# A change to a kernel

A Trainium2 kernel in Tile. Each change is traced through the code before it is run; then its result is given, and at the end why.

## The inputs

From the reference program:

~~~python
D_MODEL = 1024
BATCH = 1
SEQ = 256
DEPTH = 2
GRID_W = 64
CTX_LEN = 256
N_EVEN = (DEPTH + 1) // 2
N_ODD = DEPTH // 2
H_A = 4
DK_A = 128
DV_A = 128
H_B = 4
DK_B = 64
DV_B = 128
CONV_W = 3
CHUNK = 32
MIX_W = H_A * DV_A + H_B * DV_B
N_HEADS_C = 8
N_KV_C = 2
GROUP_C = N_HEADS_C // N_KV_C
HEAD_DIM = 128
AXIS_DIM = HEAD_DIM // 2
Q_BLOCK = 128
ROPE_THETA = 10000.0
D_QKV_C = (N_HEADS_C + 2 * N_KV_C) * HEAD_DIM
D_FF = ((8 * D_MODEL // 3 + 255) // 256) * 256
AB_SPLIT = (H_A * DK_A, H_A * DV_A, H_A * DV_A, H_A * DK_A, H_A * DK_A,
            2 * H_B * DK_B, H_B * DV_B, H_B * DV_B, 4 * H_B)
D_AB_IN = sum(AB_SPLIT)
CHUNK_2 = 64
N_MIXERS = 2
N_CONV_LAYERS = (DEPTH + 1) // 2
N_GDN_LAYERS = DEPTH // 2
CONV_WIDTH = 3
GDN_HEADS = 8
GDN_HEAD_DIM = D_MODEL // GDN_HEADS
GDN_QK_DIM = GDN_HEADS * GDN_HEAD_DIM
GDN_V_DIM = GDN_HEADS * GDN_HEAD_DIM
GDN_CONV_WIDTH = 4
GDN_IN_DIM = 2 * GDN_QK_DIM + 2 * GDN_V_DIM + 2 * GDN_HEADS
N_GROUPS = 8
TOP_K = 2
def setup_inputs(seed=0):
    out = dict(first_inputs(seed))
    for name, value in second_inputs(seed + 1).items():
        if name != "x":
            out[name + "_2"] = value
    return out
def setup_inputs(seed=0):
    import zlib
    import numpy as np
    out = dict(_drawn_inputs(seed))
    spreads = {}
    factors = {'hgrn_lb': 3.114,
     'ab_out_g': 4.707,
     'attn_qk_g': 8.0,
     'gdn_norm_w_2': 32.196,
     'moe_group_b_2': 4.625,
     'moe_expert_b_2': 13.532}
    for name, (base, spread) in spreads.items():
        noise = np.random.default_rng([zlib.crc32(name.encode()), seed]).standard_normal(out[name].shape)
        drawn = base * np.exp(spread * noise) if base else spread * noise
        out[name] = __import__('jax').numpy.asarray(drawn.astype(out[name].dtype))
    for name, factor in factors.items():
        out[name] = (out[name] * factor).astype(out[name].dtype)
    return out
~~~

## The kernel

This version passes the check below. Parts that the changes do not touch are left out, as marked.

~~~python
import math
from contextlib import ExitStack
import numpy as np
import concourse.bass as bass
import concourse.tile as tile
from concourse import mybir
from concourse._compat import with_exitstack
FT = mybir.dt.float32
BF = mybir.dt.bfloat16
FR = mybir.dt.float32r
I32 = mybir.dt.int32
AF = mybir.ActivationFunctionType
OP = mybir.AluOpType
AX = mybir.AxisListType
PSUM = bass.MemoryType.PSUM
D = 1024
KD = 8
DFF = 2816
NCH = DFF // 128
EPS = 1e-6
CTX, LAT = 0, 1
def bc(ap, axis, n):
    a = ap.unsqueeze(axis)
    shape = list(a.shape)
    shape[axis] = n
    return a.to_broadcast(shape)
def rev(ap):
    return ap.rearrange("p (s t) -> p s t", s=2)[:, :, ::-1]
def seq(ap):
    return ap.rearrange("p (s t) -> p s t", s=2)
class Net:
    NR2 = 6
    def __init__(self, ctx, tc, P):
        self.ctx, self.tc, self.nc, self.P = ctx, tc, tc.nc, P
        nc = self.nc
        self.flip = 0
        self.const = ctx.enter_context(tc.tile_pool(name="const", bufs=1))
        self.wk = ctx.enter_context(tc.tile_pool(name="wk", bufs=2))
        self.ps = ctx.enter_context(tc.tile_pool(name="ps", bufs=1, space=PSUM))
        self.ring = None
        self.Xl = self.const.tile([128, 2, 1024], FT, name="Xl")
        self.X = [self.Xl[:, 0, :], self.Xl[:, 1, :]]
        self.set_banks(A=(0, 1, 2, 3), B=(0, 1, 2, 3), Y=(4, 5, 6, 7), F=(4, 5, 6, 7))
        self.setup()
    def pool(self, st, name, bufs=1):
        return st.enter_context(self.tc.tile_pool(name=name, bufs=bufs, reuse_waits="tile"))
    def bank(self, group, shape, dt=FT):
        banks = self.banks[group]
        i = banks.pop(0)
        banks.append(i)
        return self.ps.tile(list(shape), dt, name=f"b{i}", tag=f"b{i}", bufs=1)
    def set_banks(self, **groups):
        self.banks = {k: list(v) for k, v in groups.items()}
    def A(self, shape=(128, 512), dt=FT):
        return self.bank("A", shape, dt)
    def B(self, shape=(128, 512), dt=FT):
        return self.bank("B", shape, dt)
    def Y(self, shape=(128, 512), dt=FT):
# ... lines 59 to 66 stand in the diff
    def open_hi(self, st, bufs=3):
        self.whi = self.pool(st, "whi", bufs)
    def wsplit(self, x):
        hl = [self.whi.tile([128, 1024], FR, name=n, tag=n) for n in ("whi", "wlo")]
        return self.split(x, *[t.rearrange("p (a b) -> p a b", a=x.shape[1]) for t in hl])
    def split(self, x, hi, lo):
        self.act(hi, x, AF.Copy)
        self.nc.vector.tensor_tensor(lo, x, hi.bitcast(FT), op=OP.subtract)
        return hi, lo
    def mm3(self, out, l, r, start=True, stop=True):
# ... lines 77 to 86 stand in the diff
                yield w[:, :, b:b + 256]
    def cols256(self, view, c0, n):
        for w in self.load_cols(view, c0, n):
            p = [self.wsplit(w[:, 4 * i:4 * i + 4]) for i in range(2)]
            yield lambda k, p=p: [v[:, k % 4] for v in p[k // 4]]
    def cols128(self, view, c0, n):
        for w in self.load_cols(view, c0, n):
            for i in range(2):
                p = self.wsplit(w[:, :, 128 * i:128 * i + 128])
                yield lambda k, p=p: [v[:, k] for v in p]
    def out_weights(self, view, nch):
        m = self.slab_n // 1024
        for a in range(0, nch, m):
            w = self.slab().rearrange("p (k n) -> p k n", k=m)
# ... lines 101 to 104 left out
    def dma(self, out, in_):
        self.nc.sync.dma_start(out=out, in_=in_)
    def mm(self, out, lhsT, rhs, start=True, stop=True, **kw):
        self.nc.tensor.matmul(out, lhsT, rhs, start=start, stop=stop, skip_group_check=True, **kw)
# ... lines 109 to 111 left out
    def act(self, out, in_, f, **kw):
        self.nc.scalar.activation(out, in_, f, **kw)
    def copy(self, out, in_):
        self.flip ^= 1
        if self.flip:
            self.act(out, in_, AF.Copy)
        else:
            self.nc.vector.tensor_copy(out, in_)
# ... lines 120 to 125 left out
    def tt(self, out, a, b, op, eng=None):
        (eng or self.nc.vector).tensor_tensor(out, a, b, op=op)
    def stt(self, out, in0, s, in1, op0, op1, **kw):
        self.nc.vector.scalar_tensor_tensor(out, in0, s, in1, op0=op0, op1=op1, **kw)
# ... lines 130 to 135 left out
    def setup(self):
        nc, P, c = self.nc, self.P, self.const
# ... lines 138 to 147 left out
        self.ones = c.tile([128, 128], FT, name="ones")
# ... lines 149 to 166 left out
    def silu_cols(self, conds, name):
        nc = self.nc
        cs = self.const.tile([128, 8, 32], FT, name=name)
        nc.vector.memset(cs, 0.0)
        for i, cvec in enumerate(conds):
            t = self.col8(self.wk, cvec, f"cvec{i}")
            s = self.wk.tile([128, 8], FT, name="csig", tag="csig")
            self.act(s, t, AF.Sigmoid)
            nc.vector.tensor_mul(cs[:, :, i], s, t)
        return cs
    def ada_new(self, name, nc_, b):
        t = self.const.tile([128, nc_, 6, 8], FT, name=name)
        bt = self.const.tile([128, 6, 8], FT, name=name + "b")
        self.dma(bt, b.rearrange("(m p k) -> p m k", m=6, k=8))
        return t, bt
# ... lines 182 to 209 stand in the diff
        for kq in range(4):
            self.tr(pt[:, kq, :], row.rearrange("q (p k) -> q k p", k=4)[:, kq, :])
        ptv = pt.rearrange("p k (m g r) -> p m g k r", m=2, g=2)
        for cnd in range(ncond):
            nc.vector.tensor_tensor(
                a[:, cnd, m0:m0 + 2, :].rearrange("p m (g k) -> p m g k", g=2), ptv[:, :, :, :, cnd],
                bt[:, m0:m0 + 2, :].rearrange("p m (g k) -> p m g k", g=2), op=OP.add)
        yield
    def mod_cols(self, pool, adaT, g, which, cnd, name):
        t = pool.tile([128, 8], FT, name=name, tag=name)
        a = adaT[0]
        self.stt(t, a[:, cnd, which + 1, :], 1.0, g, OP.add, OP.mult)
        return t, a[:, cnd, which, :]
    def gate_bc(self, pool, adaT, g, which, cnd, name):
        nc = self.nc
        gc = self.wk.tile([128, 8], FT, name="gcol", tag="gcol")
        nc.vector.tensor_mul(gc, adaT[0][:, cnd, which, :], g)
        out = pool.tile([128, 1024], FT, name=name, tag=name)
        ov = out.rearrange("t (p k) -> t k p", k=8)
        for hf in range(2):
            dg = self.wk.tile([128, 4, 128], FT, name="diag", tag="diag", bufs=1)
            nc.vector.tensor_tensor(dg, bc(self.ident, 1, 4), bc(gc[:, 4 * hf:4 * hf + 4], 2, 128), op=OP.mult)
            p = self.A((128, 4, 128))
            self.mm(p.rearrange("p a b -> p (a b)"), self.ones, dg.rearrange("p a b -> p (a b)"))
            self.copy(ov[:, 4 * hf:4 * hf + 4, :], p)
        return out
    def norm_scale(self, x, xn):
        nc = self.nc
        ssq = self.wk.tile([128, 1], FT, name="ssq", tag="ssq", bufs=4)
        self.act(xn.rearrange("t k p -> t (k p)"), x, AF.Square, accum_out=ssq)
        rs = self.rstd(ssq, D)
        nc.vector.tensor_scalar(xn, x.rearrange("t (p k) -> t k p", k=8), rs[:, 0:1], None, op0=OP.mult)
# ... lines 242 to 248 stand in the diff
            for j in range(4):
                self.tr(p[:, j, :], xn[:, 4 * k4 + j, :])
            ks = slice(4 * k4, 4 * k4 + 4)
            if f32 is None:
                t = pool.tile([128, 4, 128], FT, name="nt", tag="nt", bufs=2)
            else:
                t = f32[:, ks, t0:t0 + 128]
            for j in range(4):
                k = 4 * k4 + j
                self.affine(t[:, j], p[:, j, :], A[:, k:k + 1], B[:, k:k + 1])
            if f32 is None:
                hi, lo = hT[0][:, ks, t0:t0 + 128], hT[1][:, ks, t0:t0 + 128]
                self.act(hi, t, AF.Copy)
                nc.vector.tensor_tensor(lo, t, hi.bitcast(FT), op=OP.subtract)
    def resid(self, X, b, y, gb):
# ... lines 264 to 268 left out
        s = self.wk.tile([128, 1], FT, name="ssum", tag="ssum", bufs=4)
        nc.vector.tensor_add(s, ssq[:, 0:1], ssq[:, 1:2])
        rs = self.rstd(s, D)
        for h in range(2):
            sl = slice(h * 512, (h + 1) * 512)
            self.stt(tmp[:, sl], y[h], rs[:, 0:1], gb[:, sl], OP.mult, OP.mult)
            nc.vector.tensor_add(X[b][:, sl], X[b][:, sl], tmp[:, sl])
    def new_hT(self, pool, T, name):
        return tuple(pool.tile([128, 8, T], FR, name=f"{name}{i}", tag=f"{name}{i}") for i in range(2))
    def proj_tok(self, out, hT, b, w):
        for k in range(KD):
            self.mm3(out, [h[:, k, b * 128:(b + 1) * 128] for h in hT], w(k), start=(k == 0), stop=(k == KD - 1))
# ... lines 281 to 287 stand in the diff
                self.mm3(ys[bi][h], [a[:, ch % 2, bi * 128:(bi + 1) * 128] for a in l],
                         [v[:, h * 512:(h + 1) * 512] for v in w], start=(ch == 0), stop=(ch == nch - 1))
        tail = []
        for ch, w in enumerate(self.out_weights(view, nch)):
            if ch % 2 == 0:
                l = lhs(ch // 2)
            if ch < nch - 2:
                for bi in range(len(blks)):
# ... lines 296 to 371 stand in the diff
        lf, F, on = self.log1p(pg_, e, [64, 512], "fg")
        self.stt(lf, x, 0.0, lf, OP.min, OP.subtract)
        nat = [(pl if i == 1 else pg_).tile([64, 512], FT, name=f"nat{i}") for i in range(3)]
        nc.gpsimd.memset(on, 1.0)
        nc.vector.tensor_tensor_scan(F, on, lf, 0.0, op0=OP.mult, op1=OP.add)
        u = ig
        nc.vector.tensor_sub(u, ig, F)
        M = x
        nc.vector.tensor_tensor_scan(M, on, u, 0.0, op0=OP.mult, op1=OP.max)
        em = e
# ... lines 382 to 393 stand in the diff
        qz = pl.tile([128, 4, 512], FT, name="qz")
        nc.gpsimd.memset(qz, 0.0)
        kT = pl.tile([128, 2, 512], FT, name="kTb")
        for c, wp in enumerate(self.cols128(w_in, 2560, 512)):
            p = self.A((128, 2, 256))
            for t in range(2):
                self.proj_feat(p[:, t], wp, hT, slice(256 * t, 256 * t + 256))
            sg_ = pc.tile([128, 512], FT, name="cvx", tag="cvx", bufs=2)
            y = pc.tile([128, 2, 256], FT, name="cvy", tag="cvy", bufs=2)
            w = lambda j: self.abc[:, j * 4 + c:j * 4 + c + 1]
            self.act(y, p, AF.Copy, scale=w(1))
            self.stt(y[:, :, 1:], p[:, :, :255], w(0), y[:, :, 1:], OP.mult, OP.add)
# ... lines 406 to 411 stand in the diff
                    self.stt(qz[r, 2 * c + hh, :], yf[r], 0.125, sg_[r], OP.mult, OP.mult)
            else:
                nc.vector.tensor_mul(kT[:, c - 2, :], yf, sg_)
        vb = pl.tile([128, 4, 4, 129], FT, name="vb")
        nc.gpsimd.memset(vb[:, :, :, 128:129], 1.0)
        for i, wp in enumerate(self.cols256(w_in, 3072, 512)):
            for b in range(4):
# ... lines 419 to 424 stand in the diff
               [(0, 0, 1), (0, 2, 4), (1, 0, 4), (2, 2, 3), (3, 2, 4)])
        for h in range(4):
            W = [pw.tile([128, 10, 128], FT, name=f"W{d}", tag="W") for d in range(2)]
            at = [{}, {}]
            for d in range(2):
                r = 32 * d + h
                pm = self.B()
                self.mm(pm, self.ident[:64, r:r + 1].to_broadcast([64, 128]), nat[1])
                n = 0
                for s, t0, t1 in use[d]:
                    m = t1 - t0
                    wv = W[d][:, n:n + m, :].rearrange("p a b -> p (a b)")
                    self.act(wv, pm[:, t0 * 128:t1 * 128], AF.Exp, scale=-1.0, bias=ucol[:, s, r:r + 1])
                    for t in range(t0, t1):
                        at[d][s, t] = n + t - t0
                        if t == s:
                            sgn = 1 if d == 0 else -1
                            nc.gpsimd.affine_select(W[d][:, n + t - t0, :], W[d][:, n + t - t0, :],
                                                    pattern=[[sgn, 128]], compare_op=OP.is_ge, fill=0.0,
                                                    base=0, channel_multiplier=-sgn)
# ... lines 445 to 455 left out
            for t in range(4):
                p = self.Y((128, 2, 256))
# ... lines 458 to 462 left out
                den = wk.tile([128, 2], FT, name="den", tag="den", bufs=4)
                self.act(den, p[:, :, 128], AF.Abs)
                nc.vector.tensor_tensor(den, den, ecol[:, t, h:64:32], op=OP.max)
                nc.vector.reciprocal(den, den)
                oo = o[:, t, 4 + h, :]
                nc.vector.tensor_scalar(oo, p[:, 0, 0:128], den[:, 0:1], None, op0=OP.mult)
# ... lines 469 to 486 stand in the diff
        self.set_banks(A=(0, 1), B=(2, 3), K=(4, 5), Y=(6, 7))
        pl = self.pool(st, "hg", 2)
        p1 = self.pool(st, "hg1")
# ... lines 490 to 519 left out
        for hp in range(2):
# ... lines 521 to 552 left out
    def hgrn_core(self, pl, h, d, pz, q, v, vm, am, po, lb, oml, rstf):
        nc = self.nc
        T = lambda nm, n=512: pl.tile([128, n], FT, name=nm, tag=nm)
# ... lines 556 to 558 left out
        lf, kk = T("lf"), T("kk")
        self.act(lf, pz, AF.Sigmoid)
        self.act(kk, pz, AF.Sigmoid, scale=-1.0)
        self.act(lf, lf, AF.Ln, scale=omc, bias=lbc)
        nc.gpsimd.tensor_scalar(kk, kk, omc, None, op0=OP.mult)
# ... lines 564 to 630 left out
        nc, P = self.nc, self.P
        pl = self.pool(st, "abo")
        self.set_banks(A=(0, 1, 2, 3), Y=(4, 5, 6, 7), F=(3,))
# ... lines 634 to 641 left out
        for i, c0 in enumerate((1024, 3584)):
# ... lines 643 to 666 left out
    def mixer_c(self, st, hT, X, gb):
        nc, P = self.nc, self.P
        pl = self.pool(st, "at")
        self.set_banks(A=(0, 1, 2), B=(3, 4, 5), Y=(6, 7))
        wv = P["attn_w_qkv"][0].rearrange("(p k) n -> p k n", k=8)
        cs = pl.tile([128, 2, 2, 64], FT, name="rope")
# ... lines 673 to 675 left out
        self.dma(qg, bass.AP(tensor=g_.tensor, offset=g_.offset, ap=[[0, 128], [128, 2], [1, 128]]))
# ... lines 677 to 732 left out
        for g in range(2):
            for b in range(2):
# ... lines 735 to 749 left out
                po = self.Y((128, 4, 128))
# ... lines 751 to 758 left out
        self.set_banks(A=(0, 1, 2, 3), Y=(4, 5, 6, 7), F=(0, 1, 2, 3))
        self.out_pass(P["attn_w_out"][0].rearrange("(k p) n -> p k n", p=128), 8,
                      lambda i: [t[:, 2 * i:2 * i + 2] for t in oT], (2, 3), X, gb)
    def dump(self, X):
        for b in range(4):
            self.dma(self.P["y"][b * 128:(b + 1) * 128, :], X[b])
    def block1(self):
        nc, P = self.nc, self.P
        stop = P.get("stop")
        with ExitStack() as st:
# ... lines 769 to 773 left out
            self.dma(Xc, P["ctx"][0].rearrange("(b t) d -> t b d", t=128))
            self.dma(self.Xl, P["x"][0].rearrange("(b t) d -> t b d", t=128))
            self.cs1 = self.silu_cols([P["c_ctx"], P["c"][0]], "cs1")
            self.ada1 = [self.ada_new(f"ada1_{l}", 2, P["ada_b"][l]) for l in range(2)]
# ... lines 778 to 792 stand in the diff
                    try:
                        next(fills[0])
                        begun[0] = True
                        n -= 1
                    except StopIteration:
# ... lines 798 to 844 stand in the diff
            s = width - 1 - k
            self.stt(y[:, s:], x[:, :256 - s], cols(k), y[:, s:], OP.mult, OP.add)
    def mixer_conv(self, st, hT, gb):
        nc, P = self.nc, self.P
        pl = self.pool(st, "cv", 2)
# ... lines 850 to 852 left out
        self.set_banks(A=(0, 1, 2, 3), Y=(4, 5, 6, 7))
        wv = P["conv_in_w_2"][0].rearrange("(p k) n -> p k n", k=8)
        mT = p1.tile([128, 8, 256], FT, name="mT")
        for s in range(4):
            ws = [self.cols128(wv, g * 1024 + s * 256, 256) for g in (1, 2, 0)]
            for c in range(2):
                wp = [next(w) for w in ws]
                ch = 2 * s + c
# ... lines 861 to 873 left out
    def out_proj(self, pl, aT, w, gb):
        def lhs(i):
            hl = [pl.tile([128, 2, 256], FR, name=f"a{j}", tag=f"a{j}") for j in range(2)]
            return self.split(aT[:, 2 * i:2 * i + 2, :], *hl)
        self.out_pass(w.rearrange("(k p) n -> p k n", p=128), 8, lhs, (0, 1), self.X, gb)
    def mixer_gdn(self, st, norm, gb):
        nc, P, wk = self.nc, self.P, self.wk
        p1 = self.pool(st, "gd1")
        ph = self.pool(st, "gdh")
        hT = self.new_hT(ph, 256, "hT")
        self.open_ring(st, 4096, 3)
        self.open_hi(st, 2)
        self.set_banks(A=(0, 1, 2, 3), B=(4, 5), Y=(6, 7))
# ... lines 887 to 889 left out
        wv = P["gdn_in_w_2"][0].rearrange("(p k) n -> p k n", k=8)
# ... lines 891 to 893 left out
        for i, nm in enumerate(("gdn_a_log_2", "gdn_dt_bias_2")):
# ... lines 895 to 899 left out
        ws = self.wsplit(wbx)
# ... lines 901 to 914 left out
        sp, _, _ = self.log1p(p1, e, [128, 2, 8], "sp")
# ... lines 916 to 923 left out
        pg = self.A((128, 2, 256))
# ... lines 925 to 990 left out
        pl = self.pool(sj, "gd", 2)
        self.set_banks(A=(0, 1, 2, 3, 4, 5), Y=(6, 7))
# ... lines 993 to 995 left out
        for hg in range(2):
# ... lines 997 to 1061 left out
            for c in range(2):
                col = lambda t, h4: t[:, c * 8 + 4 * hg + h4:c * 8 + 4 * hg + h4 + 1]
                R = vb[:, :, c, :]
# ... lines 1065 to 1080 left out
                po = self.Y((128, 4, 128))
# ... lines 1082 to 1099 left out
        self.set_banks(A=(0, 1, 2, 3), Y=(4, 5, 6, 7))
        self.out_proj(self.pool(st, "gdo", 2), oT, P["gdn_out_w_2"][0], gb)
    def first_max(self, v, n, nm):
        nc, pl = self.nc, self.rt
        m = pl.tile([128, 2], FT, name=nm + "m")
        nc.vector.reduce_max(m, v, axis=AX.X)
        eq = pl.tile([128, 2, n], FT, name=nm + "e")
        nc.vector.tensor_tensor(eq, v, bc(m, 2, n), op=OP.is_equal)
        nc.vector.tensor_tensor(eq, eq, bc(self.desc, 1, 2), op=OP.mult)
        t = pl.tile([128, 2], FT, name=nm + "t")
        nc.vector.reduce_max(t, eq, axis=AX.X)
        oh = pl.tile([128, 2, n], FT, name=nm + "o")
# ... lines 1112 to 1135 stand in the diff
        xn = p1.tile([128, 2, 8, 128], FT, name="xnm")
# ... lines 1137 to 1143 stand in the diff
            for k in range(KD):
                self.mm(pr[:, b, :73], hT[:, k, b * 128:(b + 1) * 128], rw[:, k, :], start=False, stop=(k == KD - 1))
        R = lambda nm, *s: rt.tile([128, *s], FT, name=nm)
        lg = R("lg", 2, 73)
        nc.vector.tensor_copy(lg, pr[:, :, :73])
        oh, gm = self.first_max(lg[:, :, 0:8], 8, "g")
        ge, ps = R("ge", 2, 8), R("psel", 2)
        nc.vector.tensor_tensor(ge, lg[:, :, 0:8], bc(gm, 2, 8), op=OP.subtract)
        self.act(ge, ge, AF.Exp)
        nc.vector.reduce_sum(ps, ge, axis=AX.X)
        nc.vector.reciprocal(ps, ps)
        pe, els = R("pe", 2, 8, 8), R("els", 2, 8)
        nc.vector.tensor_tensor(pe, lg[:, :, 8:72].rearrange("t b (g e) -> t b g e", g=8), bc(oh, 3, 8), op=OP.mult)
# ... lines 1157 to 1213 left out
        ps = self.A((128, 2, 128))
# ... lines 1215 to 1218 left out
        wg = P["moe_w_gate_2"][l].rearrange("e (p k) n -> p e k n", k=8)
# ... lines 1220 to 1222 left out
            def f():
                v = self.slab().rearrange("p (e g k n) -> p e g k n", e=4, g=2, k=2)
                for i, w in enumerate((wg, wu)):
                    self.dma(v[:, :, i].rearrange("p e k n -> p e (k n)"),
                             w[:, 4 * g:4 * g + 4, 2 * s:2 * s + 2, :].rearrange("p e k n -> p e (k n)"))
                return v
            return f
        def dn_loader(g, s):
            def f():
                v = self.slab().rearrange("p (e c n) -> p e c n", e=2, c=2)
                self.dma(v.rearrange("p e c n -> p e (c n)"),
                         wd[:, 4 * g + 2 * s:4 * g + 2 * s + 2].rearrange("p e c n -> p e (c n)"))
                return v
            return f
        def sh_loader(i):
            def f():
                v = self.slab()[:, :3072].rearrange("p (g k n) -> p g k n", g=3, k=8)
                for j, nm in enumerate(("shared_w_gate_2", "shared_w_up_2")):
                    self.dma(v[:, j], P[nm][l].rearrange("(p k) n -> p k n", k=8)[:, :, 128 * i:128 * i + 128])
                self.dma(v[:, 2].rearrange("p a b -> p (a b)"), P["shared_w_down_2"][l][128 * i:128 * i + 128, :])
                return v
# ... lines 1244 to 1335 left out
    def overflow(self, tab, os_, g1, g2, xn, A, B, wg, wu, wd, Yacc):
        nc, tc = self.nc, self.tc
        with ExitStack() as st:
            pl = self.pool(st, "ovf")
            n = nc.values_load(tab[0:1, 0:1], min_val=0, max_val=15)
            with tc.For_i(0, n, 1) as i:
# ... lines 1342 to 1364 left out
                pg = self.A()
# ... lines 1366 to 1381 left out
                for hf in range(2):
                    sl = slice(hf * 512, (hf + 1) * 512)
                    py = self.A()
                    for c in range(2):
                        self.mm(py[:32, :], hdT[:, c, :], d[:, c, sl], start=(c == 0), stop=(c == 1))
                    nc.vector.tensor_copy(ysb[:, sl], py[:32, :])
                    for b in range(2):
                        self.mm(Yacc[b][hf], gT[:, b, :], ysb[:, sl], start=False, stop=False)
                nc.vector.tensor_scalar(os_, os_, -32.0, None, op0=OP.add)
    def prep2(self):
        nc, P = self.nc, self.P
        self.cs2 = self.silu_cols([P["c_2"][0]], "cs2")
        self.ada2 = [self.ada_new(f"ada2_{l}", 1, P["ada_b_2"][l]) for l in range(2)]
        self.ng2 = self.const.tile([128, 2, 4, 8], FT, name="ng2")
        self.dma(self.ng2, P["norm_w_2"].rearrange("l j (p k) -> p l j k", k=8))
# ... lines 1397 to 1403 stand in the diff
        self.ones_b = c.tile([128, 128], BF, name="ones_b")
        nc.vector.memset(self.ones_b, 1.0)
        self.iota0 = c.tile([128, 32], FT, name="iota0")
        nc.gpsimd.iota(self.iota0, pattern=[[1, 32]], base=0, channel_multiplier=0, allow_small_or_imprecise_dtypes=True)
        self.iota1 = c.tile([128, 32], FT, name="iota1")
# ... lines 1409 to 1416 stand in the diff
            stop = P.get("stop")
            for l in range(2):
                a = self.ada2[l]
# ... lines 1420 to 1426 stand in the diff
                    hp = self.pool(s2, "h5")
                    gb = self.gate_bc(hp, a, self.ng2[:, l, 1], 2, 0, "gb1")
                    if l == 0:
                        hT = self.new_hT(hp, 256, "hT")
                        norm(hp, hT)
                        self.mixer_conv(s2, hT, gb)
                    else:
                        self.mixer_gdn(s2, lambda hT: norm(hp, hT), gb)
                if stop == 5 + 2 * l:
                    return
                with ExitStack() as s2:
                    hp = self.pool(s2, "h6")
                    A, B = self.mod_cols(self.wk, a, self.ng2[:, l, 2], 3, 0, "mA1")
                    gb = self.gate_bc(hp, a, self.ng2[:, l, 3], 5, 0, "gb1")
# ... lines 1441 to 1443 left out
def host_consts():
# ... lines 1445 to 1456 left out
    T, axis = 256, 64
# ... lines 1458 to 1479 left out
    arrays, P = {}, {}
# ... lines 1481 to 1484 left out
        P[name] = nc.dram_tensor(f"in_{name}_dram", a.shape, mybir.dt.from_np(a.dtype), kind="ExternalInput").ap()
# ... lines 1486 to 1490 left out
~~~

## The check

Each version is built for the chip and then run in the instruction-level simulator with its race detector on. The run must end, and the outputs must be finite and agree with the reference within bounds. A version can fail by a data race, a semaphore race, a deadlock, NaN or inf, wrong values, a read of memory that it has not written, or a refusal by the build. The simulator fills memory that was never written with NaN and refuses most reads of bytes that still belong to an earlier tile. Tile gives a tile its slot at its first write; tiles of one tag take their slots in the order in which the code first writes them, while other ready work may be reordered; a deadlock over slots is found when the kernel is built. The race detector takes semaphore waits and drains, with what follows from them, as order. Queue order serves between TensorE's matmuls and transposes, except in the row-tile case below; on another engine it does not order a compute instruction's write after an earlier compute instruction's read, whatever the distance. It also counts as data races, when nothing orders them, two engines on one PSUM bank and 32-partition quadrant, reads included; two matmuls from different row tiles of one tiling mode into one bank and quadrant; and two Pool instructions in which different Q7 cores both read or both write the same 16 partitions, the cores being counted from each operand's start partition. A wait on an engine's compute instruction covers its earlier compute instructions. Most reads of SBUF or PSUM bytes last written under another tensor's name are refused, padding included.

## Change 1, to the kernel above

~~~diff
--- before.py
+++ after.py
@@ -59,8 +59,8 @@
         return self.bank("Y", shape, dt)
     def F(self, shape=(128, 512), dt=FT):
         return self.bank("F", shape, dt)
-    def slab(self):
-        return self.ring.tile([128, self.slab_n], FT, name="slab", tag="slab")
+    def slab(self, ring=None):
+        return (ring or self.ring).tile([128, self.slab_n], FT, name="slab", tag="slab")
     def open_ring(self, st, n, bufs):
         self.slab_n, self.nring = n, bufs
         self.ring = self.pool(st, "ring", bufs)
@@ -77,10 +77,10 @@
         self.mm(out, l[0], r[0], start=start, stop=False)
         self.mm(out, l[0], r[1], start=False, stop=False)
         self.mm(out, l[1], r[0], start=False, stop=stop)
-    def load_cols(self, view, c0, n):
+    def load_cols(self, view, c0, n, ring=None):
         m = self.slab_n // 8
         for a in range(c0, c0 + n, m):
-            w = self.slab().rearrange("p (k n) -> p k n", k=8)
+            w = self.slab(ring).rearrange("p (k n) -> p k n", k=8)
             e = min(m, c0 + n - a)
             self.dma(w[:, :, :e], view[:, :, a:a + e])
             for b in range(0, e, 256):
@@ -182,28 +182,49 @@
     def ada_pair(self, *a):
         for _ in self.ada_steps(*a):
             pass
+    def open_ada(self, st, bufs):
+        self.aring = self.pool(st, "ada", bufs)
+    def ada_slab(self, w, k, m):
+        s = self.aring.tile([128, 2, 1024], FT, name="aslab", tag="aslab")
+        self.dma(s, w.rearrange("(p k) (m n) -> p k m n", k=8, m=6)[:, k:k + 2, m, :])
+        return s
+    def ada_sums(self, adaT, w, cs, m, conds):
+        nc = self.nc
+        a, bt = adaT
+        n = len(conds)
+        acc = [self.aring.tile([128, 1024], FT, name="acc", tag="acc", bufs=2) for _ in conds]
+        for k in range(0, 8, 2):
+            s = self.ada_slab(w, k, m)
+            for j in range(2):
+                for i, cnd in enumerate(conds):
+                    c = cs[:, k + j, cnd:cnd + 1]
+                    if k + j == 0:
+                        nc.vector.tensor_scalar(acc[i], s[:, j], c, None, op0=OP.mult)
+                    else:
+                        self.stt(acc[i], s[:, j], c, acc[i], OP.mult, OP.add)
+            if k < 6:
+                yield
+        p = self.F((128, 2, 8))
+        for i in range(n):
+            for k in range(8):
+                self.mm(p[:, i, k:k + 1], acc[i].rearrange("q (p k) -> q k p", k=8)[:, k, :], self.ones[:, 0:1])
+        nc.vector.tensor_tensor(a[:, conds[0]:conds[0] + n, m, :], p[:, :n], bc(bt[:, m, :], 1, n), op=OP.add)
+        yield
     def ada_steps(self, adaT, w, cs, m0, ncond):
         nc = self.nc
         a, bt = adaT
         pg = self.F()
-        nk = self.slab_n // 1024
-        wv = w.rearrange("(p h k) n -> p h k n", h=8 // nk, k=nk)
-        for kh in range(8 // nk):
-            sl = []
-            for mi in range(2):
-                s = self.slab()
-                v = s.rearrange("p (k n) -> p k n", k=nk)
-                self.dma(v, wv[:, kh, :, (m0 + mi) * 1024:(m0 + mi + 1) * 1024])
-                sl.append(v)
-            for k in range(nk):
-                kk = kh * nk + k
+        for kh in range(0, 8, 2):
+            sl = [self.ada_slab(w, kh, m0 + mi) for mi in range(2)]
+            for k in range(2):
                 for mi in range(2):
                     for gq in range(2):
                         j = 2 * mi + gq
                         rhs = sl[mi][:, k, :].rearrange("q (p k) -> q p k", k=8)[:, :, gq * 4:gq * 4 + 4]
-                        self.mm(pg[32 * j:32 * j + 32, :], cs[:, kk, :], rhs, start=(kk == 0), stop=(kk == 7),
+                        self.mm(pg[32 * j:32 * j + 32, :], cs[:, kh + k, :], rhs, start=(kh + k == 0), stop=(kh + k == 7),
                                 tile_position=(0, 32 * j))
-            yield
+            if kh < 6:
+                yield
         row = self.wk.tile([128, 512], FT, name="adarow", tag="adarow", bufs=1)
         nc.vector.tensor_copy(row, pg)
         pt = self.F((128, 4, 128))
@@ -242,7 +263,7 @@
     def norm_T(self, pool, x, A, B, hT, t0, xn=None, f32=None):
         nc = self.nc
         if xn is None:
-            xn = pool.tile([128, 8, 128], FT, name="xn", tag="xn", bufs=2)
+            xn = pool.tile([128, 8, 128], FT, name="xn", tag="xn")
         self.norm_scale(x, xn)
         for k4 in range(2):
             p = self.A((128, 4, 128))
@@ -281,7 +302,7 @@
     def proj_feat(self, out, w, hT, t=slice(None)):
         for k in range(KD):
             self.mm3(out, w(k), [h[:, k, t] for h in hT], start=(k == 0), stop=(k == KD - 1))
-    def out_pass(self, view, nch, lhs, blks, X, gb):
+    def out_pass(self, view, nch, lhs, blks, X, gb, fill=None):
         ys = [[self.Y(), self.Y()] for _ in blks]
         def mul(bi, ch, l, w):
             for h in range(2):
@@ -296,76 +317,93 @@
                     mul(bi, ch, l, w)
             else:
                 tail.append((ch, l, w))
+            if fill:
+                fill(ch)
         for bi, b in enumerate(blks):
             for t in tail:
                 mul(bi, *t)
             self.resid(X, b, ys[bi], gb)
-    def ffn(self, st, w_in, w_out, hT, halves, X, gbs, fill):
+    def ffn(self, w_in, w_out, norm, halves, X, gates, fill, in_steps, out_steps):
         nc = self.nc
-        pool = self.pool(st, "ffn")
         T = 256 * len(halves)
-        hid = pool.tile([128, NCH, T], FT, name="hid")
-        wv = w_in.rearrange("(p k) (g n) -> p k g n", k=8, g=2)
-        ws = [self.load_cols(wv[:, :, g, :], 0, DFF) for g in range(2)]
-        for s in range(NCH // 2):
-            w2 = [next(w) for w in ws]
-            for c in range(2):
-                w = [self.wsplit(v[:, :, 128 * c:128 * c + 128]) for v in w2]
-                w = [lambda k, p=p: [v[:, k] for v in p] for p in w]
-                pg, pu = self.A(), self.A()
-                for t in range(len(halves)):
-                    tt = slice(256 * t, 256 * t + 256)
-                    self.proj_feat(pg[:, tt], w[0], hT, tt)
-                    self.proj_feat(pu[:, tt], w[1], hT, tt)
-                sg = pool.tile([128, T], FT, name="sg", tag="sg", bufs=2)
-                self.act(sg, pg[:, :T], AF.Silu)
-                nc.vector.tensor_mul(hid[:, 2 * s + c, :], sg, pu[:, :T])
-                fill()
-        fill(0)
-        for t, blks in enumerate(halves):
-            def lhs(i):
-                hl = [pool.tile([128, 2, 256], FR, name=f"hid{j}", tag=f"hid{j}", bufs=2) for j in range(2)]
-                return self.split(hid[:, 2 * i:2 * i + 2, 256 * t:256 * t + 256], *hl)
-            self.out_pass(w_out.rearrange("(c p) n -> p c n", p=128), NCH, lhs, blks, X, gbs[t])
+        def every(steps):
+            def f(i):
+                n = int((i + 1) * steps) - int(i * steps)
+                if n:
+                    fill(n)
+            return f
+        with ExitStack() as st:
+            pool = self.pool(st, "ffn")
+            hid = pool.tile([128, NCH, T], FT, name="hid")
+            self.open_ada(st, 2)
+            wv = w_in.rearrange("(p k) (g n) -> p k g n", k=8, g=2)
+            rings = (self.ring, self.pool(st, "ring2", 2))
+            ws = [self.load_cols(wv[:, :, g, :], 0, DFF, rings[g]) for g in range(2)]
+            with ExitStack() as s2:
+                self.set_banks(A=(0, 1, 2, 3), F=(4, 5, 6, 7))
+                hT = self.new_hT(self.pool(s2, "ffx"), T, "hT")
+                pg = self.pool(s2, "ffg")
+                norm(pg, hT)
+                for s in range(NCH // 2):
+                    w2 = [next(w) for w in ws]
+                    for c in range(2):
+                        w = [self.wsplit(v[:, :, 128 * c:128 * c + 128]) for v in w2]
+                        w = [lambda k, p=p: [v[:, k] for v in p] for p in w]
+                        ps = [self.A() for _ in range(2)]
+                        for t in range(len(halves)):
+                            tt = slice(256 * t, 256 * t + 256)
+                            for i in range(2):
+                                self.proj_feat(ps[i][:, tt], w[i], hT, tt)
+                        sg = pg.tile([128, T], FT, name="sg", tag="nt", bufs=2)
+                        self.act(sg, ps[0][:, :T], AF.Silu)
+                        nc.vector.tensor_mul(hid[:, 2 * s + c, :], sg, ps[1][:, :T])
+                        every(in_steps)(2 * s + c)
+            self.set_banks(A=(0, 1, 2, 3), F=(0, 1, 2, 3), Y=(4, 5, 6, 7))
+            po = self.pool(st, "ffo", 2)
+            gbs = gates(po)
+            for t, blks in enumerate(halves):
+                def lhs(i):
+                    hl = [po.tile([128, 2, 256], FR, name=f"hid{j}", tag=f"hid{j}") for j in range(2)]
+                    return self.split(hid[:, 2 * i:2 * i + 2, 256 * t:256 * t + 256], *hl)
+                self.out_pass(w_out.rearrange("(c p) n -> p c n", p=128), NCH, lhs, blks, X, gbs[t], every(out_steps))
+            fill(0)
     def mixer_ab(self, st, hT, X, gates, fill):
         nc, P = self.nc, self.P
         w_in = P["ab_w_in"][0].rearrange("(p k) n -> p k n", k=8)
         op_ = self.pool(st, "ab_o")
         o = op_.tile([128, 4, 8, 128], FT, name="ab_o")
         with ExitStack() as s2:
-            self.mlstm(s2, w_in, hT, o)
-        fill(10)
+            self.mlstm(s2, w_in, hT, o, fill)
         with ExitStack() as s2:
             self.hgrn(s2, w_in, hT, o)
         pg = self.pool(st, "ab_g")
         self.ab_out(st, w_in, hT, o, X, gates(pg))
-    def mlstm(self, st, w_in, hT, o):
+    def mlstm(self, st, w_in, hT, o, fill):
         nc, P, wk = self.nc, self.P, self.wk
         self.set_banks(A=(0, 1), B=(2, 3, 4), Y=(5, 6), F=(7,))
         pl = self.pool(st, "ml")
         sg = ExitStack()
+        self.open_ada(sg, 2)
         pg_, pc = self.pool(sg, "mlg"), self.pool(sg, "mlc", 2)
         wr = pg_.tile([128, 8, 16], FT, name="wbg")
         self.dma(wr, w_in[:, :, 4096:4112])
-        wg = pg_.tile([128, 8, 128], FT, name="wbgx")
-        nc.gpsimd.memset(wg, 0.0)
-        gb = pg_.tile([1, 128], FT, name="gbrow")
-        nc.vector.memset(gb, 0.0)
+        ws = [pg_.tile([128, 8, 128], FR, name=f"wbg{i}") for i in range(2)]
+        gb = pg_.tile([128, 1], FT, name="gbcol")
+        nc.gpsimd.memset(gb, 0.0)
+        zero = pg_.tile([128, 128], FT, name="zero")
+        nc.gpsimd.memset(zero, 0.0)
+        for t in ws:
+            nc.gpsimd.tensor_copy(t, bc(zero, 1, 8))
         for src, dst in ((0, 0), (2, 32), (1, 64), (3, 96)):
-            nc.gpsimd.tensor_copy(wg[:, :, dst:dst + 4], wr[:, :, 4 * src:4 * src + 4])
-            self.dma(gb[:, dst:dst + 4], P["ab_gate_b"][0, src:src + 1, :])
-        one = pg_.tile([1, 512], FT, name="one_row")
-        nc.vector.memset(one, 1.0)
-        pg = self.A()
-        ws = self.split(wg, *[pg_.tile([128, 8, 128], FR, name=f"wbg{i}") for i in range(2)])
-        self.mm(pg, gb, one, start=True, stop=False)
-        for k in range(KD):
-            self.mm3(pg, [v[:, k, :] for v in ws], [h[:, k, :] for h in hT], start=False, stop=(k == KD - 1))
+            self.split(wr[:, :, 4 * src:4 * src + 4], *[t[:, :, dst:dst + 4] for t in ws])
+            self.dma(gb[dst:dst + 4, :], P["ab_gate_b"][0, src:src + 1, :].rearrange("o h -> h o"))
+        pg = self.B()
+        self.proj_feat(pg, lambda k: [v[:, k] for v in ws], hT)
         ig = pg_.tile([64, 512], FT, name="ig")
         x = pg_.tile([64, 512], FT, name="fgx")
         for dst, r in ((ig, 0), (x, 64)):
-            nc.vector.tensor_copy(dst[0:32, :], pg[r:r + 32, :])
-            nc.vector.tensor_copy(seq(dst[32:64, :]), rev(pg[r + 32:r + 64, :]))
+            nc.vector.tensor_scalar(dst[0:32, :], pg[r:r + 32, :], gb[r:r + 32, :], None, op0=OP.add)
+            nc.vector.tensor_scalar(seq(dst[32:64, :]), rev(pg[r + 32:r + 64, :]), gb[r + 32:r + 64, :], None, op0=OP.add)
         e = pg_.tile([64, 512], FT, name="fge")
         self.act(e, x, AF.Abs)
         self.act(e, e, AF.Exp, scale=-1.0)
@@ -382,12 +420,12 @@
         nc.vector.tensor_add(em, F, M)
         self.act(em, em, AF.Exp, scale=-1.0)
         for i, t in enumerate((u, M, em)):
-            nc.gpsimd.tensor_copy(nat[i][0:32, :], t[0:32, :])
-            nc.gpsimd.tensor_copy(seq(nat[i][32:64, :]), rev(t[32:64, :]))
+            self.copy(nat[i][0:32, :], t[0:32, :])
+            self.copy(seq(nat[i][32:64, :]), rev(t[32:64, :]))
         ucol = pl.tile([128, 4, 64], FT, name="ucol")
         ecol = pl.tile([128, 4, 64], FT, name="ecol")
         for i, dst in ((0, ucol), (2, ecol)):
-            p = self.A((128, 4, 64))
+            p = self.B((128, 4, 64))
             for b in range(4):
                 self.tr(p[:, b, :], nat[i][:, b * 128:(b + 1) * 128])
             nc.vector.tensor_copy(dst, p)
@@ -406,6 +444,7 @@
             self.stt(y[:, :, :255], p[:, :, 1:], w(2), y[:, :, :255], OP.mult, OP.add)
             yf = y.rearrange("p s t -> p (s t)")
             self.act(sg_, yf, AF.Sigmoid)
+            fill(1)
             if c < 2:
                 for hh in range(2):
                     r = slice(64 * hh, 64 * hh + 64)
@@ -419,6 +458,9 @@
                 p = self.A()
                 self.proj_tok(p[:, :256], hT, b, wp)
                 self.copy(vb[:, b, 2 * i:2 * i + 2, 0:128], p[:, :256].rearrange("t (h e) -> t h e", h=2))
+                if b % 2:
+                    fill(1)
+        fill(8)
         sg.close()
         pw = self.pool(st, "mlw", 3)
         use = ([(0, 0, 4), (1, 1, 4), (2, 2, 4), (3, 3, 4)],
@@ -469,18 +511,13 @@
                 self.stt(oo, p[:, 1, 0:128], den[:, 1:2], oo, OP.mult, OP.add)
     def log1p(self, pl, e, shape, nm):
         nc = self.nc
-        y = pl.tile(shape, FT, name=nm + "y")
-        d = pl.tile(shape, FT, name=nm + "d")
-        z = pl.tile(shape, FT, name=nm + "z")
+        y, d, z = (pl.tile(shape, FT, name=nm + c) for c in "ydz")
         nc.vector.tensor_scalar(y, e, 1.0, None, op0=OP.add)
-        nc.vector.tensor_scalar(d, y, 1.0, None, op0=OP.subtract)
+        nc.vector.tensor_scalar(z, e, -0.5, 1.0, op0=OP.mult, op1=OP.add)
+        self.stt(d, y, 1.0, e, OP.subtract, OP.subtract)
         self.act(y, y, AF.Ln)
-        nc.vector.tensor_scalar(z, d, 0.0, None, op0=OP.is_equal)
-        nc.vector.tensor_add(d, d, z)
-        nc.vector.tensor_add(y, y, z)
-        nc.vector.reciprocal(d, d)
-        nc.vector.tensor_mul(y, y, d)
-        nc.vector.tensor_mul(y, y, e)
+        nc.vector.tensor_mul(d, d, z)
+        nc.vector.tensor_sub(y, y, d)
         return y, d, z
     def hgrn(self, st, w_in, hT, o):
         nc = self.nc
@@ -778,15 +815,15 @@
             ng = self.const.tile([128, 2, 4, 8], FT, name="ng1")
             self.dma(ng, P["norm_g"].rearrange("l j (p k) -> p l j k", k=8))
             a0, a1 = self.ada1
-            self.ada_pair(a0, P["ada_w"][0], self.cs1, 0, 2)
+            with ExitStack() as s2:
+                self.open_ada(s2, 6)
+                self.ada_pair(a0, P["ada_w"][0], self.cs1, 0, 2)
             v1 = self.rows_to_cols(
                 [P["hgrn_lb"].rearrange("d j (h p) -> (d j h) p", p=128),
                  P["ab_conv"][0].rearrange("j (c p) -> (j c) p", p=128),
                  P["ab_out_g"][0].rearrange("(h p) -> h p", p=128)], 44, "v1")
             self.hlb, self.abc, self.outg = v1[:, 0:24], v1[:, 24:36], v1[:, 36:44]
             fills = [self.ada_steps(a0, P["ada_w"][0], self.cs1, m, 2) for m in (2, 4)]
-            fills += [self.ada_steps(a1, P["ada_w"][1], self.cs1, m, 2) for m in (0, 2, 4)]
-            fills += self.prep2()
             begun = [False]
             def run_fill(n=1):
                 while fills and (n > 0 or begun[0]):
@@ -798,47 +835,42 @@
                         fills.pop(0)
                         begun[0] = False
             def norm(pool, a, l, j, hT, conds, base=0):
+                for c in conds:
+                    A, B = self.mod_cols(self.wk, a, ng[:, l, j], 3 * j // 2, c, f"mA{c}")
+                    for i in range(2):
+                        self.norm_T(pool, X[2 * c + i], A, B, hT, 256 * (c - base) + 128 * i)
+            def norm_own(*a):
                 with ExitStack() as s3:
-                    tp = self.pool(s3, "xn")
-                    for c in conds:
-                        A, B = self.mod_cols(self.wk, a, ng[:, l, j], 3 * j // 2, c, f"mA{c}")
-                        for i in range(2):
-                            self.norm_T(tp, X[2 * c + i], A, B, hT, 256 * (c - base) + 128 * i)
+                    norm(self.pool(s3, "xn", 2), *a)
             with ExitStack() as s2:
                 hp = self.pool(s2, "h1")
                 hT = self.new_hT(hp, 512, "hT")
-                norm(hp, a0, 0, 0, hT, (CTX, LAT))
+                norm_own(a0, 0, 0, hT, (CTX, LAT))
                 self.mixer_ab(s2, hT, X, lambda pool: [self.gate_bc(pool, a0, ng[:, 0, 1], 2, c, f"gb{c}") for c in (CTX, LAT)],
                               run_fill)
             if stop == 1:
                 return self.dump(X)
-            with ExitStack() as s2:
-                self.set_banks(A=(0, 1, 2, 3), Y=(4, 5, 6, 7), F=(4, 5, 6, 7))
-                hp = self.pool(s2, "h2")
-                hT = self.new_hT(hp, 512, "hT")
-                norm(hp, a0, 0, 2, hT, (CTX, LAT))
-                gbs = [self.gate_bc(hp, a0, ng[:, 0, 3], 5, c, f"gb{c}") for c in (CTX, LAT)]
-                self.ffn(s2, P["ffn_w_in"][0], P["ffn_w_out"][0], hT, ((0, 1), (2, 3)), X, gbs,
-                         run_fill)
+            fills += [self.ada_sums(a1, P["ada_w"][1], self.cs1, m, (CTX, LAT) if m < 2 else (LAT,)) for m in range(6)]
+            fills += self.prep2()
+            self.ffn(P["ffn_w_in"][0], P["ffn_w_out"][0], lambda pool, hT: norm(pool, a0, 0, 2, hT, (CTX, LAT)), ((0, 1), (2, 3)), X,
+                     lambda pool: [self.gate_bc(pool, a0, ng[:, 0, 3], 5, c, f"gb{c}") for c in (CTX, LAT)],
+                     run_fill, 2, 0.35)
             if stop == 2:
                 return self.dump(X)
             with ExitStack() as s2:
                 hp = self.pool(s2, "h3")
                 hT = self.new_hT(hp, 512, "hT")
-                norm(hp, a1, 1, 0, hT, (CTX, LAT))
+                norm_own(a1, 1, 0, hT, (CTX, LAT))
                 gb = self.gate_bc(hp, a1, ng[:, 1, 1], 2, LAT, "gb1")
                 self.mixer_c(s2, hT, X, gb)
             if stop == 3:
                 return self.dump(X)
-            with ExitStack() as s2:
-                self.set_banks(A=(0, 1, 2, 3), Y=(4, 5, 6, 7), F=(4, 5, 6, 7))
-                hp = self.pool(s2, "h4")
-                hT = self.new_hT(hp, 256, "hT")
-                norm(hp, a1, 1, 2, hT, (LAT,), 1)
-                gb = self.gate_bc(hp, a1, ng[:, 1, 3], 5, LAT, "gb1")
-                self.ffn(s2, P["ffn_w_in"][1], P["ffn_w_out"][1], hT, ((2, 3),), X, [gb],
-                         run_fill)
-                run_fill(100)
+            self.ffn(P["ffn_w_in"][1], P["ffn_w_out"][1], lambda pool, hT: norm(pool, a1, 1, 2, hT, (LAT,), 1), ((2, 3),), X,
+                     lambda pool: [self.gate_bc(pool, a1, ng[:, 1, 3], 5, LAT, "gb1")], run_fill, 0.5, 0.25)
+            if fills:
+                with ExitStack() as s2:
+                    self.open_ada(s2, 3)
+                    run_fill(100)
     def conv_taps(self, y, x, cols, width):
         self.act(y, x, AF.Copy, scale=cols(width - 1))
         for k in range(width - 1):
@@ -1112,24 +1144,19 @@
         nc.vector.tensor_tensor(oh, eq, bc(t, 2, n), op=OP.is_equal)
         return oh, m
     def router_weights(self, l):
-        nc, P = self.nc, self.P
-        w = self.const.tile([128, 8, 73], FT, name=f"rw{l}")
-        t = self.wk.tile([128, 512], FT, name="rwt", tag="adarow", bufs=1).rearrange("p (k n) -> p k n", k=8)
-        t2 = self.wk.tile([128, 8, 9], FT, name="rwu", tag="rwu", bufs=1)
-        self.dma(t, P["moe_expert_w_2"][l].rearrange("(p k) n -> p k n", k=8))
-        self.dma(t2[:, :, 0:8], P["moe_group_w_2"][l].rearrange("(p k) n -> p k n", k=8))
-        self.dma(t2[:, :, 8:9], P["shared_gate_w_2"][l].rearrange("(p k) n -> p k n", k=8))
-        nc.gpsimd.tensor_copy(w[:, :, 8:72], t)
-        nc.gpsimd.tensor_copy(w[:, :, 0:8], t2[:, :, 0:8])
-        nc.gpsimd.tensor_copy(w[:, :, 72:73], t2[:, :, 8:9])
-        b = self.const.tile([1, 73], FT, name=f"rb{l}")
-        nc.vector.memset(b, 0.0)
+        P, pl = self.P, self.rt
+        w = pl.tile([128, 8, 73], FT, name="rw")
+        for nm, a, b in (("moe_group_w_2", 0, 8), ("moe_expert_w_2", 8, 72), ("shared_gate_w_2", 72, 73)):
+            self.dma(w[:, :, a:b], P[nm][l].rearrange("(p k) n -> p k n", k=8))
+        b = pl.tile([1, 73], FT, name="rb")
+        self.nc.vector.memset(b, 0.0)
         self.dma(b[:, 0:8], P["moe_group_b_2"][l:l + 1, :])
         self.dma(b[:, 8:72], P["moe_expert_b_2"][l:l + 1, :])
         return w, b
     def moe(self, st, l, A, B, gb):
         nc, P, tc = self.nc, self.P, self.tc
         self.rt = rt = self.pool(st, "rt")
+        rw, rb = self.router_weights(l)
         p1 = self.pool(st, "mo1")
         pl = self.pool(st, "mo", 2)
         hT = p1.tile([128, 8, 256], FT, name="hTm")
@@ -1137,7 +1164,6 @@
         self.set_banks(A=(0, 1, 2, 3), Y=(4, 5, 6, 7))
         for b in range(2):
             self.norm_T(None, self.X[b], A, B, None, 128 * b, xn=xn[:, b], f32=hT)
-        rw, rb = self.rw[l]
         pr = self.A((128, 2, 256))
         for b in range(2):
             self.mm(pr[:, b, :73], self.ones[0:1, :], rb, start=True, stop=False)
@@ -1397,7 +1423,6 @@
         v = self.rows_to_cols([P["conv_w_2"][0].rearrange("j (c p) -> (j c) p", p=128), P["gdn_norm_w_2"]], 25, "v2")
         self.cw2, self.gnw = v[:, 0:24], v[:, 24:25]
         self.gcw = self.rows_to_cols([P["gdn_conv_w_2"][0].rearrange("j (c p) -> (j c) p", p=128)], 96, "v3")
-        self.rw = [self.router_weights(l) for l in range(2)]
         c = self.const
         self.strict_b = c.tile([128, 128], BF, name="strict_b")
         nc.vector.tensor_copy(self.strict_b, self.cst[:, 4, :])
@@ -1409,8 +1434,7 @@
         nc.vector.tensor_scalar(self.iota1, self.iota0, 1.0, None, op0=OP.add)
         self.desc = c.tile([128, 8], FT, name="desc")
         nc.vector.tensor_scalar(self.desc, self.iota0[:, 0:8], -1.0, 8.0, op0=OP.mult, op1=OP.add)
-        return [self.ada_steps(self.ada2[l], P["ada_w_2"][l], self.cs2, m, 1)
-                for l in range(2) for m in (0, 2, 4)]
+        return [self.ada_sums(self.ada2[l], P["ada_w_2"][l], self.cs2, m, (0,)) for l in range(2) for m in range(6)]
     def block2(self):
         P = self.P
         with ExitStack() as st:
@@ -1420,7 +1444,7 @@
                 def norm(pool, hT):
                     A, B = self.mod_cols(self.wk, a, self.ng2[:, l, 0], 0, 0, "mA1")
                     with ExitStack() as s3:
-                        tp = self.pool(s3, "xn")
+                        tp = self.pool(s3, "xn", 2)
                         for b in range(2):
                             self.norm_T(tp, self.X[b], A, B, hT, 128 * b)
                 with ExitStack() as s2:
~~~

### Trace

1. Inventory, in diff order.
- `slab`/`load_cols`: optional ring argument.
- `open_ada`, `ada_slab`, `ada_sums`: new pool `ada`, tags `aslab` and `acc`, one F bank per sum. `ada_steps` now reads `aslab` tiles.
- `norm_T`: tag `xn` loses `bufs=2`.
- `out_pass`: optional `fill`.
- `ffn`: owns its pools, adds `ring2`, `ffx`, `ffg`, `ffo`, and shares tag `nt` with `sg`.
- `mixer_ab`/`mlstm`: fills move inside; gate weights are split in place; the bias becomes a column; the gate bank comes from B; `nat` copies use `self.copy`.
- `log1p`: new formula.
- `block1`: fills queued in two stages, `prep2` moved later.
- Router weights go from const to pool `rt`; `prep2` returns `ada_sums`.

2. `ada_steps`. The old row was `p*8 + h*nk + k`. The new view `"(p k) (m n) -> p k m n"` with `[:, k:k + 2, m, :]` gives row `p*8 + k`, paired with `cs[:, kh + k, :]`. For kh=0 the columns are 0,1; for kh=6 they are 6,7, with `start` at 0 and `stop` at 7. Two `aslab` slots are live per trip. Could `bufs=2` block? The next trip's DMA needs only the matmuls of this trip, all issued earlier, so no cycle arises.

3. The four column groups of `pg` use one row tile and partitions 32j. The Trainium skill's TensorE and PSUM pages allow different column tiles in one bank, and their quadrants are separate zero regions, so each `start` clears only its own bits.

4. `ada_sums` values. `acc[q, n]` collects `cs[q,k]*w[q*8+k, n]` for k=0..7; k+j=0 writes by `tensor_scalar`, so nothing unwritten is read. The matmul takes `acc` as `"q (p k) -> q k p"[:, k, :]`, a 128×128 stationary operand, with `ones[:, 0:1]` moving. The output at partition p is the sum over q of column p*8+k. The bias is `"(m p k) -> p m k"`, the same index. Shapes of the final add are [128,n,8] throughout.

5. Each of those matmuls has `start=True` in one bank. Does a later start destroy earlier columns? The skill's PSUM page says `first_mm` clears bits, not data, and no column accumulates twice. The add reads only `p[:, :n]`, all of it written.

6. Conditions. For a1, m=0,1 cover CTX and LAT, and m=2..5 only LAT, stored at `a[:, 1:2, m, :]`. Readers are `norm_own(a1, 1, 0, ..., (CTX, LAT))` using m 0 and 1, the gate `2 ... LAT`, the norm with `(LAT,)` on m 3 and 4, and the gate `5 ... LAT`. No reader meets an unwritten CTX entry. ada2 has one condition and writes 0:1.

7. `run_fill`. The loop runs `while fills and (n > 0 or begun[0])`, and `begun` stays true until StopIteration. A call with n=1 therefore finishes a whole generator. In `mlstm`, four `fill(1)` calls come from the conv loop, so the two a0 generators finish there, before `gates(pg)` and before `sg.close()`.

8. In the first ffn, `every(2)` gives n=2 for i=0, 10 and 21. The queue holds 6 + 12 = 18 generators and there are 22 calls, so it empties during the input phase. Later calls, `fill(0)` included, do nothing. The a1 values thus precede mixer_c and no generator outlives its `aring`. The second ffn finds an empty queue; `if fills` is false.

9. Banks. `mlstm` has F=(7,): `pg` takes b7, is copied to `row`, and only then `pt` takes b7. The gate `pg` in B is read before the B transposes reuse the group. In the ffn input phase A=(0..3) and F=(4..7), no Y being live. In the output phase the four `ys` hold 4..7 while `gate_bc` draws on 0..3. `acc` has two slots and needs at most two; the third write waits for matmuls already issued.

10. Ffn loops. With `slab_n // 8` columns a slab, 2816 columns yield 11 pieces of 256 for each g, against 11 `next` calls. Each ring has its own order. In `ps[i][:, tt]` the t=0 group completes before t=1 starts in that bank, so clearing its bits is harmless. `sg` under tag `nt` is 2 KiB for T=512 and 1 KiB for T=256; slots take the maximum. `norm` finishes its `nt` uses before `sg` rotates in. One `xn` slot only serialises successive blocks.

11. Space in ffn: hid 44 KiB, ffx 32, ffg 8, ada 16+8, plus `ring2`, whose slab size is set in lines left out, as is the main ring. The total cannot be formed. After ffx and ffg close, ffo needs 16 for gates and 8 for hid0/hid1, less than the 40 freed. Pools close in reverse order.

12. `mlstm` weights. `zero` is memset, then each FR tile is filled by `tensor_copy(t, bc(zero, 1, 8))`, all from partition 0, so core shares match. `split` then writes 4-column strips at 0, 32, 64, 96 through ACT and DVE; Tile orders these. `proj_feat` reads all 128 columns, every one written.

13. Bias. `gb` is memset on all 128 partitions, then four [4,1] DMAs land at 0, 32, 64, 96 with sources 0, 2, 1, 3, the same mapping as the weights. `pg[r:r + 32]` and `gb[r:r + 32]` start on the same partition; `gb` is fp32 SBUF, a legal [P,1] scalar, and PSUM supplies one tensor input. The r=64 half lands in `x`.

14. `self.copy(nat[i]...)` alternates ACT and DVE on SBUF operands with one reversed input. Both halves 0:32 and 32:64 are written before the transposes.

15. `log1p`. d = (y−1)−e, z = 1−e/2, result ln(y) − d·z. For e→0 with y=1: 0 + e·1 = e. For e=1: d=0. The correction should be about −d/y, and z is near 1/y on [0,1]. The d line reads y before the Ln overwrites it. The caller's reuse of d and z as `F` and `on` follows the last reads.

16. Router. `self.rt` is assigned before `router_weights(l)`. Columns 0:8, 8:72, 72:73 cover 73; `rb` is memset, so column 72 is 0. The printed user of `self.rw` is gone.

17. `prep2` now runs after mixer_ab, with A=(0..3), F=(3,) last set; its results are first needed in the fills and block2. The body of `rows_to_cols` is left out.

18. Weighing. No fault follows from the printed lines. The riskiest new access is the `ada_sums` read of `p[:, :n]` after sixteen starts in one bank, closed by the distinct column `p[:, i, k:k + 1]` and by bits, not data, being cleared. The remaining doubt is SBUF space during ffn, which the unseen ring size decides. The forecast is a pass.

Verdict before the run: it passes the check (chance of passing: 77 in 100).

### Result

The version passed the check.

## Why change 1 passed

A near version read memory that it had not written, or went out of bounds:

~~~text
RuntimeError: Attempt to read data for sbuf tensor ada1_1_102 (id: 20) accessed memory that's uninitialized
~~~

From that version to this one (the hunks that bear on the fault; 7 others are left out):

~~~diff
--- before.py
+++ after.py
@@ -189,13 +189,14 @@
         self.dma(s, w.rearrange("(p k) (m n) -> p k m n", k=8, m=6)[:, k:k + 2, m, :])
         return s
-    def ada_sums(self, adaT, w, cs, m, ncond):
+    def ada_sums(self, adaT, w, cs, m, conds):
         nc = self.nc
         a, bt = adaT
-        acc = [self.aring.tile([128, 1024], FT, name="acc", tag="acc", bufs=2) for _ in range(ncond)]
+        n = len(conds)
+        acc = [self.aring.tile([128, 1024], FT, name="acc", tag="acc", bufs=2) for _ in conds]
         for k in range(0, 8, 2):
             s = self.ada_slab(w, k, m)
             for j in range(2):
-                for i in range(ncond):
-                    c = cs[:, k + j, i:i + 1]
+                for i, cnd in enumerate(conds):
+                    c = cs[:, k + j, cnd:cnd + 1]
                     if k + j == 0:
                         nc.vector.tensor_scalar(acc[i], s[:, j], c, None, op0=OP.mult)
@@ -205,8 +206,8 @@
                 yield
         p = self.F((128, 2, 8))
-        for i in range(ncond):
+        for i in range(n):
             for k in range(8):
                 self.mm(p[:, i, k:k + 1], acc[i].rearrange("q (p k) -> q k p", k=8)[:, k, :], self.ones[:, 0:1])
-        nc.vector.tensor_tensor(a[:, :ncond, m, :], p[:, :ncond], bc(bt[:, m, :], 1, ncond), op=OP.add)
+        nc.vector.tensor_tensor(a[:, conds[0]:conds[0] + n, m, :], p[:, :n], bc(bt[:, m, :], 1, n), op=OP.add)
         yield
     def ada_steps(self, adaT, w, cs, m0, ncond):
@@ -833,23 +835,23 @@
                         fills.pop(0)
                         begun[0] = False
-            def norm(a, l, j, hT, conds, base=0):
+            def norm(pool, a, l, j, hT, conds, base=0):
+                for c in conds:
+                    A, B = self.mod_cols(self.wk, a, ng[:, l, j], 3 * j // 2, c, f"mA{c}")
+                    for i in range(2):
+                        self.norm_T(pool, X[2 * c + i], A, B, hT, 256 * (c - base) + 128 * i)
+            def norm_own(*a):
                 with ExitStack() as s3:
-                    tp = self.pool(s3, "xn")
-                    for c in conds:
-                        A, B = self.mod_cols(self.wk, a, ng[:, l, j], 3 * j // 2, c, f"mA{c}")
-                        for i in range(2):
-                            self.norm_T(tp, X[2 * c + i], A, B, hT, 256 * (c - base) + 128 * i)
+                    norm(self.pool(s3, "xn", 2), *a)
             with ExitStack() as s2:
                 hp = self.pool(s2, "h1")
                 hT = self.new_hT(hp, 512, "hT")
-                norm(a0, 0, 0, hT, (CTX, LAT))
+                norm_own(a0, 0, 0, hT, (CTX, LAT))
                 self.mixer_ab(s2, hT, X, lambda pool: [self.gate_bc(pool, a0, ng[:, 0, 1], 2, c, f"gb{c}") for c in (CTX, LAT)],
                               run_fill)
             if stop == 1:
                 return self.dump(X)
-            fills += [self.ada_sums(a1, P["ada_w"][1], cs, m, n) for m, cs, n in
-                      [(m, self.cs1, 2) for m in range(2)] + [(m, self.cs1[:, :, 1:2], 1) for m in range(2, 6)]]
+            fills += [self.ada_sums(a1, P["ada_w"][1], self.cs1, m, (CTX, LAT) if m < 2 else (LAT,)) for m in range(6)]
             fills += self.prep2()
-            self.ffn(P["ffn_w_in"][0], P["ffn_w_out"][0], lambda hT: norm(a0, 0, 2, hT, (CTX, LAT)), ((0, 1), (2, 3)), X,
+            self.ffn(P["ffn_w_in"][0], P["ffn_w_out"][0], lambda pool, hT: norm(pool, a0, 0, 2, hT, (CTX, LAT)), ((0, 1), (2, 3)), X,
                      lambda pool: [self.gate_bc(pool, a0, ng[:, 0, 3], 5, c, f"gb{c}") for c in (CTX, LAT)],
                      run_fill, 2, 0.35)
@@ -859,10 +861,10 @@
                 hp = self.pool(s2, "h3")
                 hT = self.new_hT(hp, 512, "hT")
-                norm(a1, 1, 0, hT, (CTX, LAT))
+                norm_own(a1, 1, 0, hT, (CTX, LAT))
                 gb = self.gate_bc(hp, a1, ng[:, 1, 1], 2, LAT, "gb1")
                 self.mixer_c(s2, hT, X, gb)
             if stop == 3:
                 return self.dump(X)
-            self.ffn(P["ffn_w_in"][1], P["ffn_w_out"][1], lambda hT: norm(a1, 1, 2, hT, (LAT,), 1), ((2, 3),), X,
+            self.ffn(P["ffn_w_in"][1], P["ffn_w_out"][1], lambda pool, hT: norm(pool, a1, 1, 2, hT, (LAT,), 1), ((2, 3),), X,
                      lambda pool: [self.gate_bc(pool, a1, ng[:, 1, 3], 5, LAT, "gb1")], run_fill, 0.5, 0.25)
             if fills:
~~~

The easiest break lies in which condition slot of `ada1[1]` each sum fills. The tile `a` is `[128, nc_, 6, 8]` with two slots, and `CTX, LAT = 0, 1`. For m = 2 to 5 only LAT is computed, so the result must land in slot 1. The line `a[:, conds[0]:conds[0] + n, m, :]` with `(CTX, LAT) if m < 2 else (LAT,)` writes `1:2` there and `0:2` for m = 0 and 1, while `c = cs[:, k + j, cnd:cnd + 1]` takes the matching column of `cs1`.

The near version passed `self.cs1[:, :, 1:2]` with a count of 1. That picked the right input column but wrote `a[:, :ncond, m, :]`, slot 0. Slot 1 stayed unwritten for m = 2 to 5. Its readers are `gate_bc(..., 2, LAT, "gb1")`, the norm over `(LAT,)` with m 3 and 4, and the gate with m 5. The run reported uninitialized memory in `ada1_1_102`. The message names no reading instruction; the m = 2 gate before `mixer_c` is the likely one.

The deciding rule comes from the code and the message: each slot that is read must be written first.

On a chip. No chip run of this version is shown, and a pass in the simulator leaves that open.

The trace in hindsight. The forecast was right. Step 6 decided it: it listed writers and readers by m and condition, and its `a[:, 1:2, m, :]` is the write that the near version lacked. Steps 7 and 8 add that every a1 generator finishes before its readers: 18 generators against 22 calls. Step 11 left the space total open because the ring size is in left-out lines; the pass settles that it fits. Step 17 rested on the unseen body of `rows_to_cols`. Step 18 named the PSUM read as riskiest; its closing line holds, but the slot of the destination was the place that had broken nearby.

To carry over. When a change computes only some conditions of a shared tile, check that the slot written, not just the input column selected, is the slot that each later reader indexes.
